# A change to a kernel

A Trainium2 kernel in raw Bass. Each change is traced through the code before it is run; then its result is given, and at the end why.

## The inputs

From the reference program:

~~~python
D_MODEL = 1024
BATCH = 1
SEQ = 256
DEPTH = 2
HEAD_DIM = 64
A_Q_HEADS = 8
A_KV_HEADS = 2
A_BLOCK = 128
WINDOW = 128
ROPE_THETA = 10000.0
B_HEADS = 8
GRID_W = 64
NA_MAX_KH = 8
NA_KW = 16
NA_QBLOCK_W = 16
NA_SPAN_W = 2 * NA_KW
A_Q_DIM = A_Q_HEADS * HEAD_DIM
A_KV_DIM = A_KV_HEADS * HEAD_DIM
B_DIM = B_HEADS * HEAD_DIM
ATTN_IN = A_Q_DIM + 2 * A_KV_DIM + 3 * B_DIM
ATTN_OUT = A_Q_DIM + B_DIM
SSM_D_INNER = 2 * D_MODEL
SSM_HEAD_DIM = 64
SSM_HEADS = SSM_D_INNER // SSM_HEAD_DIM
SSM_GROUPS = 8
SSM_STATE = 128
SSM_CONV = 5
SSM_CHUNK = 128
SSM_CONV_DIM = SSM_D_INNER + 2 * SSM_GROUPS * SSM_STATE
SSM_IN = SSM_D_INNER + SSM_CONV_DIM + 2 * SSM_HEADS
D_FF = 4 * D_MODEL
DN_ALPHA = (2 * DEPTH) ** 0.25
DN_BETA = (8 * DEPTH) ** -0.25
LN_EPS = 1e-5
RMS_EPS = 1e-5
NEG_INF = -1e30
N_ATTN_LAYERS = (DEPTH + 1) // 2
N_SSM_LAYERS = DEPTH // 2
EPS = 1e-6
BLOCK_Q = 128
RET_HEADS = 4
RET_DK = 64
RET_DV = 128
RET_CHUNK = 128
FOX_HEADS = 4
FOX_DH = 128
MLA_HEADS = 4
def setup_inputs(seed=0):
    out = dict(first_inputs(seed))
    for name, value in second_inputs(seed + 1).items():
        if name != "x":
            out[name + "_2"] = value
    return out
def setup_inputs(seed=0):
    import zlib
    import numpy as np
    out = dict(_drawn_inputs(seed))
    spreads = {}
    factors = {'attn_sink': 8.0,
     'attn_rpb': 5.934,
     'ssm_conv_b': 3.34,
     'ssm_D': 3.925,
     'mla_q_norm_g_2': 8.0,
     'mla_kv_norm_g_2': 5.379,
     'gate_b_2': 8.0,
     'router_grp_b_2': 5.941,
     'router_exp_b_2': 8.0}
    for name, (base, spread) in spreads.items():
        noise = np.random.default_rng([zlib.crc32(name.encode()), seed]).standard_normal(out[name].shape)
        drawn = base * np.exp(spread * noise) if base else spread * noise
        out[name] = __import__('jax').numpy.asarray(drawn.astype(out[name].dtype))
    for name, factor in factors.items():
        out[name] = (out[name] * factor).astype(out[name].dtype)
    return out
~~~

## The kernel

This version passes the check below. Parts that the changes do not touch are left out, as marked.

~~~python
from contextlib import ExitStack
import numpy as np
import concourse.bass as bass
from concourse import mybir
F32 = mybir.dt.float32
I32 = mybir.dt.int32
ALU = mybir.AluOpType
ACT = mybir.ActivationFunctionType
AX = mybir.AxisListType.X
P = 128
T = 256
D = 1024
# ... lines 13 to 16 left out
CAP = 64
# ... lines 18 to 26 left out
    def at(self, *key):
        if self.counting:
            return []
        return self.known[key]
class Counted:
    def then_inc(self, sem, n=1):
        return self
# ... lines 34 to 45 left out
    def wait_ge(self, *events):
        need = {}
        for ev in events:
            for sem, value in ev if isinstance(ev, list) else [ev] if ev else []:
                need[sem] = max(need.get(sem, 0), value)
        for sem, value in need.items():
            if self.past.get(sem, 0) < value:
                self.past[sem] = value
                self.e.wait_ge(self.sems[sem], value)
    def then_inc(self, ins, *keys):
        self.n[self.sem] = self.n.get(self.sem, 0) + 1
        ins.then_inc(self.sems[self.sem], 1)
        ev = (self.sem, self.n[self.sem])
        for key in keys:
            self.board.put(key if isinstance(key, tuple) else (key,), ev)
        return ev
# ... lines 62 to 68 left out
    def mm(self, o, lhsT, rhs, start, stop):
        return self.e.matmul(o, lhsT=lhsT, rhs=rhs, start=start, stop=stop, skip_group_check=True)
    def act(self, o, i, func, bias=0.0, scale=1.0, acc=None):
        if acc is None:
            return self.e.activation(o, i, func, bias=bias, scale=scale)
        return self.e.activation(o, i, func, bias=bias, scale=scale, accum_out=acc)
# ... lines 75 to 80 left out
    def tt(self, o, a, b, op):
        return self.e.tensor_tensor(o, a, b, op)
    def cp(self, o, i):
        if self.name == "act":
            return self.e.copy(o, i)
        return self.e.tensor_copy(o, i)
# ... lines 87 to 114 left out
    def get(self, *shape):
        n = 1
        for s in shape:
            n *= s
        a = self.ap[:, self.pos:self.pos + n]
        self.pos += n
        assert self.pos <= self.size, (self.pos, self.size)
        if len(shape) == 2:
            a = a.rearrange("p (a b) -> p a b", a=shape[0])
        if len(shape) == 3:
            a = a.rearrange("p (a b c) -> p a b c", a=shape[0], b=shape[1])
        return a
def build(nc, d, out, consts):
    with ExitStack() as ctx:
        board = Board()
        at = board.at
# ... lines 131 to 135 left out
        X = sb("X", [P, 2, D])[:, :, :]
# ... lines 137 to 140 left out
        C = {}
# ... lines 142 to 149 left out
        arena = Arena(sb("arena", [P, ASZ])[:, :], ASZ)
        arena.pos = ASZ - sum(consts[name] for name in FIRST)
# ... lines 152 to 164 left out
        for e in ("pe", "act", "dve", "pool"):
            for st in STAGES:
                sems[f"{e}_{st}"] = ctx.enter_context(nc.semaphore(f"s_{e}_{st}"))
# ... lines 168 to 207 left out
        def bank(pe, *key, hold=False):
            i, was = banks.take(key, hold)
            if was is not None:
                pe.wait_ge(at("read", *was))
            return psb[i]
        def ps_of(*key):
            return banks.of(key)
        def bcast(src):
            return src.partition_broadcast(P)
        def gemm_t1(pe, key, s, n, t, ready=None, kcs=8, xt=XT, mid=None):
            w = weights(s)
            ps = bank(pe, *key, t)
            pe.wait_ge(at("w", s), None if callable(ready) else ready)
            for c in range(kcs):
                if mid and c == kcs - 2:
                    mid()
                if callable(ready) and c % 2 == 0:
                    pe.wait_ge(ready(c))
# ... lines 226 to 244 left out
        def turn(pe, key, t, src_of, n, *events):
            for c0 in range(0, n, 4):
                ps = bank(pe, *key, t, c0)
                pe.wait_ge(*[ev(c0) if callable(ev) else ev for ev in events])
# ... lines 249 to 252 left out
                pe.then_inc(ins, (*key, t, c0))
        def turned(e, key, t, dst, n, done):
            for c0 in range(0, n, 4):
                m = min(4, n - c0)
                e.wait_ge(at(*key, t, c0))
                ins = e.cp(dst[:, c0:c0 + m, t * P:(t + 1) * P],
                           ps_of(*key, t, c0)[:, 0:m * P].rearrange("p (a b) -> p a b", a=m))
                e.then_inc(ins, ("read", *key, t, c0), *([done] if c0 + m == n else []))
        def keep_clock(pe, key, n):
            for i in range(n):
                ps = bank(pe, "idle", key, i)
                pe.then_inc(pe.mm(ps, C["ident"], C["tri"], True, True), ("read", "idle", key, i))
# ... lines 265 to 269 left out
        def rows_turned_act(act, n, t, g, b, *events):
            act.wait_ge(at("xt", n, t, 0), *events)
            for c in range(4):
                ins = act.act(XT[:, c, t * P:(t + 1) * P], ps_of("xt", n, t, 0)[:, c * P:(c + 1) * P], ACT.Identity,
                              scale=g[:, c:c + 1], bias=b[:, c:c + 1])
# ... lines 275 to 300 left out
        mcol = [small[:, 288 + 48 * l:336 + 48 * l].rearrange("p (a c) -> p a c", a=6) for l in range(2)]
# ... lines 302 to 380 left out
        arena.pos = 0
# ... lines 382 to 415 left out
        def attn_pe(pe):
# ... lines 417 to 495 left out
            def between(what):
                for j in what:
                    if j < 10:
                        proj(j)
                    else:
                        out_a(j - 10)
# ... lines 502 to 518 left out
        def attn_act(act):
# ... lines 520 to 535 left out
            def exps(h):
# ... lines 537 to 540 left out
                for t in range(2):
                    act.then_inc(act.act(p_[:, t * T:(t + 1) * T], s[:, t * T:(t + 1) * T], ACT.Exp,
                                         bias=sm[:, 2 + t:3 + t], acc=sm[:, 4 + t:5 + t]), ("aexp", h))
                    if h < 8:
                        act.then_inc(act.act(sm[:, 6 + t:7 + t], sinkb[:, h:h + 1], ACT.Exp, bias=sm[:, 2 + t:3 + t]),
# ... lines 546 to 554 left out
            def between(what):
                for j in what:
                    if j < 10:
                        proj(j)
# ... lines 559 to 570 left out
        def attn_dve(v):
# ... lines 572 to 588 left out
            def scores(h):
                s, sm = a_s[h % 4], a_st[h % 4]
                if h < 8:
                    bias = C["maska"]
                else:
                    bias = abias[:, h - 8, :]
# ... lines 595 to 598 left out
                k = v.then_inc(v.stt(s, ps_of("as", h), 0.125, bias, ALU.mult, ALU.add), ("read", "as", h))
# ... lines 600 to 695 left out
        def mlp_pe(pe, l, n, hT, h0, acc, turn_0, sA, sB):
            for s in range(8):
                if s == 0:
                    for t in range(2):
                        gemm_t1(pe, ("m1", l, s), ("m1", l, s), 512, t, lambda c: at("XT two", n, t, c),
                                mid=None if t else lambda: turn_rows(pe, n, 1, X, at("x", n, 1)))
# ... lines 702 to 745 left out
        def mlp_act(act, l, hT, h0, sU):
            for t in range(2):
                act.wait_ge(at("m1", l, 0, t))
                act.then_inc(act.act(h0[:, t, :], ps_of("m1", l, 0, t), ACT.Relu), ("relu 0", l, t),
                             ("read", "m1", l, 0, t))
            for s in range(1, 8):
                for fp in range(2):
                    act.wait_ge(at("m1", l, s, fp))
                    act.then_inc(act.act(hT[:, 4 * s + 2 * fp:4 * s + 2 * fp + 2, :], two(ps_of("m1", l, s, fp)),
# ... lines 755 to 835 left out
        arena.pos = 0
# ... lines 837 to 846 left out
        def keep_mod(pool, l):
# ... lines 848 to 852 left out
            pool.landed(pool.e.dma_start(mcol[l], dmod[l].rearrange("(a x) n -> a (x n)", x=2)
                                         .rearrange("a (q c) -> q a c", c=8)), "mod", ("mcol", l))
            pool.landed(pool.e.dma_start(rcol[l], dmod[l].rearrange("(a x) n -> a (x n)", x=2)[3:5]
                                         .rearrange("a (c q) -> q a c", c=8),
                                            allow_slow_non_contiguous=True), "mod", ("mcol", l))
        def gate_rows(pool, l, i, *events):
            pool.wait_ge(at("mod", l), *events)
            pool.landed(pool.e.dma_start(GATE[i], bcast(dmod[l][2 * i:2 * i + 2, :].rearrange("a n -> (a n)")
                                                             .unsqueeze(0))), "mod", ("MOD", l, i))
        def gain_dve(v, l):
            for j in range(2):
                g = mcol[l][:, 1 + 3 * j, :]
                v.wait_ge(at("mcol", l), at("lncol"))
# ... lines 866 to 890 left out
        arena.pos = 0
# ... lines 892 to 904 left out
        arena.pos = s_pos
# ... lines 906 to 1063 left out
        def ssm_act(act):
# ... lines 1065 to 1073 left out
            for n, i in enumerate(CONV):
# ... lines 1075 to 1081 left out
                for q in range(2):
                    act.then_inc(act.act(v_[:, q, :], u[:, q, 0:T], ACT.Identity, scale=prm[:, f0 + q, 0:1],
                                         bias=prm[:, f0 + q, 5:6]), ("conv0", i, q))
                if n == 0:
# ... lines 1086 to 1089 left out
                    act.then_inc(act.act(aa, aa, ACT.Ln, bias=1.0), "dt log")
                else:
                    conv_out(n - 1)
                if n == 8:
                    act.wait_ge(at("arow mm"))
                    act.then_inc(act.cp(arow[0:32, :], ps_of("arow")[0:32, 0:T]), "arow", ("read", "arow"))
                    act.then_inc(act.act(arow[32:64, :], ps_of("arow")[32:64, 0:T], ACT.Copy, scale=-1.0), "arow",
# ... lines 1097 to 1105 left out
            def exps(i):
                E = s_E[i % 3]
                act.wait_ge(at("least", i), at("cols"))
                for o in range(2):
                    h = 2 * i + o
                    act.then_inc(act.act(E[:, o, 0:T], E[:, o, 0:T], ACT.Exp, bias=ncol[:, 0, h:h + 1]), ("exp", i))
                    act.then_inc(act.act(E[:, o, T:512], E[:, o, T:512], ACT.Exp, bias=bcol[:, 1, h:h + 1]), ("exp", i))
# ... lines 1113 to 1115 left out
            def norm_b(g):
                r = xcT[:, 2 * g, :]
                act.wait_ge(at("sn", g))
                k = act.then_inc(act.act(r, ps_of("sn", g)[:, 0:T], ACT.Ln, scale=1.0 / 256, bias=epst),
                                 ("read", "sn", g))
                act.wait_ge(k)
                act.then_inc(act.act(r, r, ACT.Exp, scale=-0.5), ("yr", g))
# ... lines 1123 to 1138 left out
        def ssm_dve(v):
# ... lines 1140 to 1150 left out
            def scale_x(g):
                for t in range(2):
                    pv_ = ps_of("sx", t, g).rearrange("p (h x) -> p h x", h=8)
                    v.wait_ge(at("sx", t, g))
                    for o, dr in ((xF, 0), (xB, 1)):
                        ov = o[:, t, g * 512:(g + 1) * 512].rearrange("p (h x) -> p h x", h=8)
                        dv_ = dtt[:, t, dr * 32 + g * 8:dr * 32 + g * 8 + 8].unsqueeze(2).to_broadcast([P, 8, 64])
# ... lines 1158 to 1165 left out
            for n, i in enumerate(CONV):
                conv(n, i)
                if n == 2:
# ... lines 1169 to 1173 left out
                    v.then_inc(v.tt(aa, dtt, ang.unsqueeze(1).to_broadcast([P, 2, 64]), ALU.mult), "a")
# ... lines 1175 to 1198 left out
            def weigh(i):
# ... lines 1200 to 1206 left out
                v.then_inc(v.tt(E[:, :, 0:512], E[:, :, 0:512], cb[:, 0:512].unsqueeze(1).to_broadcast([P, 2, 512]),
# ... lines 1208 to 1247 left out
        arena.pos = 0
# ... lines 1249 to 1252 left out
        MOD = arena.get(3, D)
# ... lines 1254 to 1257 left out
        arena.pos = xbase + 12 * T
# ... lines 1259 to 1277 left out
        def rms_rows(e, n, t, hh, x, c0=0, c1=8):
            e.wait_ge(at("rstd", n, t))
            o = hh[:, t, :].rearrange("p (c q) -> p q c", c=8)[:, :, c0:c1]
            i = x[:, t, :].rearrange("p (q c) -> p q c", c=8)[:, :, c0:c1]
            if e.name == "act":
                ins = e.act(o, i, ACT.Copy, scale=rs2[:, t:t + 1])
            else:
                ins = e.ts(o, i, rs2[:, t:t + 1], None, ALU.mult)
            e.then_inc(ins, *[("hh", n, t, c) for c in range(c0, c1, 4)])
        def turn_chunks(pe, n, t, hh):
            turn(pe, ("xt", n), t, lambda c: hh[:, t, c * P:(c + 1) * P], 8, lambda c0: at("hh", n, t, c0))
        def rms_turned(v, l, n, t):
            j = 3 * (1 - n % 2)
            rows_turned_dve(v, n, t, mcol[l][:, 1 + j, :], mcol[l][:, j, :], at("gain", l))
        def rms_turned_act(act, l, n, t):
            j = 3 * (1 - n % 2)
            rows_turned_act(act, n, t, mcol[l][:, 1 + j, :], mcol[l][:, j, :], at("gain", l))
# ... lines 1295 to 1366 left out
        arena.pos = xbase
# ... lines 1368 to 1378 left out
        arena.pos = work
# ... lines 1380 to 1397 left out
        arena.pos = after_misc
# ... lines 1399 to 1405 left out
        arena.pos = keep
        m_bufs = att_bufs()
        arena.pos = work
# ... lines 1409 to 1412 left out
        H2 = MOD[:, 0:2, :]
# ... lines 1414 to 1453 left out
        def causal_pe(pe, l, br, h, what, v_, bufs):
            sc, pr, pt, st = bufs
            k = (br, l)
            if what == "turn":
                ps = bank(pe, "ct", *k, h)
                pe.wait_ge(at("cp", *k, h))
                for (t, kc, c0) in CBL:
                    ins = pe.e.transpose(ps[:, kc * T + t * P:kc * T + (t + 1) * P], pr[h % 3][:, c0:c0 + P], C["ident"])
                pe.then_inc(ins, ("ct", *k, h))
            else:
                ps = bank(pe, "cv", *k, h)
                pe.wait_ge(at("cpt", *k, h), at("v", *k))
                hs = slice(h * P, h * P + P)
                pe.mm(ps[:, 0:T], v_[:, 0, hs], pt[h % 2][:, 0:T], True, False)
                pe.then_inc(pe.mm(ps[:, P:T], v_[:, 1, hs], pt[h % 2][:, T + P:2 * T], False, True), ("cv", *k, h))
        def causal_act(act, l, br, h, what, bufs):
            sc, pr, pt, st = bufs
            k = (br, l)
            if what == "exp":
# ... lines 1473 to 1475 left out
                for t, (o0, o1) in enumerate(CB):
                    act.then_inc(act.act(pr[h % 3][:, o0:o1], sc[h % 2][:, o0:o1], ACT.Exp,
                                         bias=st[h % 3][:, 2 + t:3 + t], acc=st[h % 3][:, 4 + t:5 + t]), ("cexp", *k, h))
# ... lines 1479 to 1489 left out
        def causal_dve(v, l, br, h, what, bufs):
            sc, pr, pt, st = bufs
            k_ = (br, l)
            if what == "scores":
                s, sm = sc[h % 2], st[h % 3]
                v.wait_ge(at("cs", *k_, h))
                if h >= 2:
                    v.wait_ge(at("cexp", *k_, h - 2))
                k = v.then_inc(v.stt(s[:, 0:384], ps_of("cs", *k_, h)[:, 0:384], 1.0, C["cm"], ALU.mult, ALU.add),
                               ("read", "cs", *k_, h))
# ... lines 1500 to 1516 left out
        def mix_pe(pe, l, nn):
# ... lines 1518 to 1537 left out
            for i in range(2):
                pe.wait_ge(at("rT", l))
                ps = [bank(pe, "rs", l, 2 * i + j) for j in range(2)]
                for k0 in range(2):
                    for j in range(2):
                        p0 = slice(64 * j, 64 * j + 64)
# ... lines 1544 to 1547 left out
                for h in (2 * i, 2 * i + 1):
                    gap(h)
                    s_ = r_s[h % 2]
                    hs = slice(h * P, h * P + P)
                    pe.wait_ge(at("rsm", l, h), at("rv ready", l))
# ... lines 1553 to 1568 left out
            def fox_scores(h):
                F = f_F[h]
                ps = bank(pe, "cs", 1, l, h)
                pe.wait_ge(at("fqk ready", l), at("F", l))
# ... lines 1573 to 1576 left out
                pe.then_inc(pe.mm(ps[:, P:384], LE, F[:, P:384], False, True), ("cs", 1, l, h))
# ... lines 1578 to 1620 left out
            def mla_scores(i):
                pe.wait_ge(at("mla ready", l))
                ps = [bank(pe, "cs", 2, l, 2 * i + j) for j in range(2)]
                for t in range(2):
# ... lines 1625 to 1627 left out
                    for j in range(2):
                        p0 = slice(64 * j, 64 * j + 64)
                        ins = pe.mm(ps[j][:, (0, P)[t]:(P, 384)[t]], qpT[p0, i, t * P:(t + 1) * P], kpT[p0, 0, 0:(t + 1) * P],
                                    False, True)
                        if t:
                            pe.then_inc(ins, ("cs", 2, l, 2 * i + j))
# ... lines 1634 to 1649 left out
            def turn_x(t, n):
                turn(pe, ("xr", l, n), t, lambda c: X[:, t, n * 512 + c * P:n * 512 + (c + 1) * P], 4,
# ... lines 1652 to 1660 left out
            def out(t, n, **between):
                ps = bank(pe, "ob", l, t, n)
                pe.wait_ge(at("w", ("ow", l, n)))
                for c in range(8):
                    if f"before_{c}" in between:
                        between[f"before_{c}"]()
# ... lines 1667 to 1674 left out
            keep_clock(pe, ("rows", l), 1)
            turn_x(1, 1)
            keep_clock(pe, ("turned", l), 1)
            router(1, 1)
            keep_clock(pe, ("logits", l), 2)
        def x_turned(e, l, t, n):
            e.wait_ge(at("xr", l, n, t, 0))
            ins = e.cp(XT[:, 4 * n:4 * n + 4, t * P:(t + 1) * P],
                       ps_of("xr", l, n, t, 0).rearrange("p (a b) -> p a b", a=4))
            e.then_inc(ins, ("xrT", l, t, n), ("read", "xr", l, n, t, 0))
        def mix_act(act, l, nn):
            act.stage(f"mix{l}")
            def gap(n):
                what, q = fill(l, n)
                if what == "gate":
                    act.wait_ge(at("g", l, q), at("ngb", l))
                    act.then_inc(act.act(gT[:, q, :], ps_of("g", l, q)[:, 0:T], ACT.Exp, bias=gb[:, q:q + 1], scale=-1.0),
                                 ("gexp", l, q), ("read", "g", l, q))
            act.wait_ge(at("rv", l, 0))
            act.then_inc(act.cp(rv[:, 0, :], ps_of("rv", l, 0)), ("rv ready", l), ("read", "rv", l, 0))
            for t in range(2):
                act.wait_ge(at("rg", l, t))
                act.then_inc(act.act(rg[:, t, :], ps_of("rg", l, t), ACT.Silu), ("rg ready", l), ("read", "rg", l, t))
# ... lines 1698 to 1703 left out
            for fp in range(2):
                act.wait_ge(at("fq", l, fp))
                act.then_inc(act.act(fqT[:, 2 * fp:2 * fp + 2, :], two(ps_of("fq", l, fp)), ACT.Copy, scale=FS),
                             ("fqk ready", l), ("read", "fq", l, fp))
            act.wait_ge(at("fk", l, 0))
            act.then_inc(act.cp(fkT[:, 0:2, :], two(ps_of("fk", l, 0))), ("fqk ready", l), ("read", "fk", l, 0))
            act.wait_ge(at("misc", l, 0))
            act.then_inc(act.cp(misc[:, 0, :], ps_of("misc", l, 0)[:, 0:452]), ("misc ready", l), ("read", "misc", l, 0))
# ... lines 1712 to 1714 left out
            act.then_inc(act.act(lt_, lt_, ACT.Ln, bias=1.0), ("lf log", l))
            act.wait_ge(at("misc ready", l))
# ... lines 1717 to 1738 left out
            for h in range(0, 4, 2):
                act.wait_ge(at("qn", l, h))
                act.then_inc(act.act(qnT[:, h:h + 2, :], two(ps_of("qn", l, h)), ACT.Copy, scale=MS), ("mla ready", l),
                             ("read", "qn", l, h))
            act.wait_ge(at("kn", l, 0))
            act.then_inc(act.cp(knT[:, 0:2, :], two(ps_of("kn", l, 0))), ("mla ready", l), ("read", "kn", l, 0))
            act.wait_ge(at("vm", l, 0))
            act.then_inc(act.cp(vM[:, 0, :], ps_of("vm", l, 0)), ("v", 2, l), ("read", "vm", l, 0))
            for t in range(2):
                turned(act, ("qpT", l), t, qpT, 2, ("mla ready", l))
            gap(17)
            act.wait_ge(at("mla ready", l))
# ... lines 1751 to 1761 left out
            square_act(act, nn + 1, 0, H2, X, at("rows", nn + 1, 0))
            x_turned(act, l, 0, 1)
            x_turned(act, l, 1, 0)
            square_act(act, nn + 1, 1, H2, X, at("rows", nn + 1, 1))
        def mix_dve(v, l, nn):
# ... lines 1767 to 1786 left out
            v.then_inc(v.cp(rv[:, 1, :], ps_of("rv", l, 1)), ("rv ready", l), ("read", "rv", l, 1))
# ... lines 1788 to 1806 left out
            for t in range(2):
# ... lines 1808 to 1811 left out
                v.wait_ge(k, at("rg ready", l))
# ... lines 1813 to 1818 left out
            v.then_inc(v.cp(fkT[:, 2:4, :], two(ps_of("fk", l, 1))), ("fqk ready", l), ("read", "fk", l, 1))
            v.wait_ge(at("misc", l, 1))
            v.then_inc(v.cp(misc[:, 1, :], ps_of("misc", l, 1)[:, 0:452]), ("misc ready", l), ("read", "misc", l, 1))
            v.wait_ge(at("misc ready", l), at("fox_fb", l))
            k = v.then_inc(v.tt(lf, misc[:, :, 0:4], fbb.unsqueeze(1).to_broadcast([P, 2, 4]), ALU.add))
# ... lines 1824 to 1860 left out
            for t in range(2):
                kv = kpt[:, t, :].rearrange("p (c x) -> p c x", c=2)
                v.wait_ge(k)
                k = rope(v, misc[:, t, 388:452].unsqueeze(1), 1, ctab[:, t * 64:t * 64 + 64],
# ... lines 1865 to 1873 left out
            v.then_inc(v.cp(knT[:, 2:4, :], two(ps_of("kn", l, 2))), ("mla ready", l), ("read", "kn", l, 2))
            v.wait_ge(at("vm", l, 1))
            v.then_inc(v.cp(vM[:, 1, :], ps_of("vm", l, 1)), ("v", 2, l), ("read", "vm", l, 1))
            for t in range(2):
                turned(v, ("kpT", l), t, kpT, 1, ("mla ready", l))
            gap(17)
            v.wait_ge(at("mla ready", l))
# ... lines 1881 to 1890 left out
            v.wait_ge(at("rw", l), at("mcol", l), at("lncol"))
# ... lines 1892 to 1894 left out
            v.then_inc(v.tt(rwg, rw, g.unsqueeze(2).to_broadcast([P, 8, 36]), ALU.mult), ("rwg", l))
            k = v.then_inc(v.tt(rws, rw, rcol[l][:, 0, :].unsqueeze(2).to_broadcast([P, 8, 36]), ALU.mult))
# ... lines 1897 to 1921 left out
            for t in range(2):
                for n in range(2):
                    o = m_o[n]
                    hs = slice(n * 512, (n + 1) * 512)
# ... lines 1926 to 1935 left out
                rms_rows(v, nn + 1, t, H2, X)
            logits(1)
        def mix_pool(pool, l, nn):
            pool.stage(f"mix{l}")
            if l:
                gate_rows(pool, 1, 2, at("free", last_over_gate[0]))
                gate_rows(pool, 1, 5, at("xy ready", 0, NP - 1, 1))
# ... lines 1943 to 1946 left out
            pool.landed(pool.e.dma_start(gq[:, 256:384], bcast(d["mla_kv_g"][l:l + 1, :])), "mla_g", ("mla_g", l))
            rstd(pool, rs8, at("rvar", l), ("rrstd", l))
            pool.wait_ge(at("yT", l, 0))
            pool.landed(pool.e.dma_start(fbb, bcast(d["fox_fb"][l:l + 1, :])), "fox_fb", ("fox_fb", l))
            rstd(pool, rs_q, at("mq var", l), ("mq rstd", l))
# ... lines 1952 to 1964 stand in the diff
        pwt = [pwt2[:, k * P:(k + 1) * P] for k in range(2)]
        xr = arena.get(D)
        xg = arena.get(8, P)
        x_s = arena.get(512)
# ... lines 1969 to 1972 left out
        arena.pos = x_h_at
# ... lines 1974 to 1977 left out
        ptok = {NP - 2: pg.rearrange("p t s -> p (t s)"), NP - 1: pwt2}
# ... lines 1979 to 1987 left out
        g_h = xg.rearrange("p a b -> p (a b)").rearrange("p (a b) -> p a b", a=4)
# ... lines 1989 to 1996 left out
        def general_pe(pe, l):
            w1v, w3v, w2v = general_views()
            for t in range(2):
                for c in range(8):
                    ins = pe.e.transpose(psb[2 * t + c // 4][:, c % 4 * P:(c % 4 + 1) * P], H2[:, t, c * P:(c + 1) * P],
# ... lines 2002 to 2025 left out
        def general_act(act, l):
            act.wait_ge(at("gen xt", l))
            for t in range(2):
                for c in range(8):
                    ins = act.act(XT[:, c, t * P:(t + 1) * P], psb[2 * t + c // 4][:, c % 4 * P:(c % 4 + 1) * P],
                                  ACT.Identity, scale=mcol[l][:, 4, c:c + 1], bias=mcol[l][:, 3, c:c + 1])
# ... lines 2032 to 2047 left out
        def general_pool(pool, l):
            pool.landed(pool.e.dma_start(X, dkeep[l]), f"gen{l}_x", ("gen x", l))
            pool.wait_ge(at("gen x", l))
            for e in range(NE):
# ... lines 2052 to 2056 left out
                for t in range(2):
                    pool.wait_ge(at("gen y", l, e, t, 0), at("gen y", l, e, t, 1))
                    o, y = g_a[:, t, :], g_y[:, t, :]
                    if e == 0:
                        ins = pool.ts(o, y, wc[:, t, 0:1], None, ALU.mult)
                    else:
                        k = pool.then_inc(pool.ts(y, y, wc[:, t, e:e + 1], None, ALU.mult))
# ... lines 2064 to 2116 left out
            general(pool, l, flag_reg(pool, l), general_pool)
            rms_pool(pool, nn)
        def moe_pe(pe, l, nn):
            pe.stage(f"moe{l}")
            ps = bank(pe, "grank", l)
# ... lines 2122 to 2141 stand in the diff
                for t in range(2):
                    ins = pe.e.transpose(ps[:, t * P:(t + 1) * P], pg[:, t, :], C["ident"])
# ... lines 2144 to 2152 stand in the diff
                pe.wait_ge(at("pw", l, i))
                if i not in ptok:
                    ins = pe.e.transpose(ps[:, 0:P], pw, C["ident"])
                else:
                    pe.wait_ge(at("pgt ready", l, NG - 1))
                    ins = pe.mm(ps[:, 0:T], pw, pgt, True, True)
                pe.then_inc(ins, ("pwt", l, i))
            def inner(i, nm):
                ps = bank(pe, nm, l, i)
# ... lines 2162 to 2168 stand in the diff
                        ins = pe.mm(ps[64 * j:64 * j + 64, :], xg[:, c, 64 * j:64 * j + 64], w[j][:, c, :], c == 0,
                                    c == 7)
                pe.then_inc(ins, (nm, l, i), ("free", (nm, l, i, 0)), ("free", (nm, l, i, 1)))
            def turn_h(i):
                ps = bank(pe, "xht", l, i)
# ... lines 2174 to 2177 left out
            def outer(i):
                ps = [bank(pe, "xy", l, i, n) for n in range(2)]
                w = [weights(("exp_w2", l, i, j)) for j in range(2)]
                pe.wait_ge(at("xht ready", l, i), at("w", ("exp_w2", l, i, 0)), at("w", ("exp_w2", l, i, 1)))
# ... lines 2182 to 2202 left out
            def combine(i, n):
# ... lines 2204 to 2206 left out
                pe.wait_ge(at("pwt ready", l, i), at("xy ready", l, i, n))
                pe.then_inc(pe.mm(ys[n], pwt[i % 2], x_y[:, n * 512:(n + 1) * 512], i % 4 == 0, i in LAST),
                            ("xc", l, i, n))
            def scatter(g):
                for n in range(2):
                    pe.wait_ge(at("pgt ready", l, g), at("yg", l, g, n))
                    for t in range(2):
                        ps = bank(pe, "xo", l, g, t, n)
                        pe.then_inc(pe.mm(ps, pgt[:, t * P:(t + 1) * P], x_y[:, n * 512:(n + 1) * 512], True, True),
                                    ("xo", l, g, t, n))
            def to_tokens(i, n, ts_):
                g = NG + i - (NP - 2)
                pe.wait_ge(at("pwt ready", l, i), at("xy ready", l, i, n))
                for t in ts_:
# ... lines 2221 to 2233 stand in the diff
                    ins = pe.mm(rank[:, o], C["ones"], x[:, t, :], t == 0, t == 1)
            pe.then_inc(ins, ("counts", l))
            banks.drop(("rank", l))
            ys = [bank(pe, "ys", l, n, hold=True) for n in range(2)]
# ... lines 2238 to 2252 stand in the diff
                    scatter(NG - 1)
                inner(i, "exp_w3")
                if i == 0:
                    turn_w(0)
                    gather(1, 0)
# ... lines 2258 to 2280 left out
            for n in range(2):
                banks.drop(("ys", l, n))
            general(pe, l, reg, general_pe)
            if l == 0:
                turn_chunks(pe, nn, 0, hrows)
# ... lines 2286 to 2299 stand in the diff
                    if g:
                        act.wait_ge(at("xg", l, 4 * g - 1, 4))
                    act.then_inc(act.cp(xr[:, n * 512:(n + 1) * 512], ps_of("xr", l, g, n)), ("xr ready", l, g, n),
                                 ("read", "xr", l, g, n))
            group_rows(0)
# ... lines 2305 to 2307 left out
            for i in range(NP):
# ... lines 2309 to 2313 left out
                if i % 4 == 3 and i + 1 < NP:
                    group_rows(i // 4 + 1)
# ... lines 2316 to 2318 left out
                act.then_inc(act.cp(x_ht, ps_of("xht", l, i).rearrange("p (a b) -> p a b", a=4)),
                             ("xht ready", l, i), ("read", "xht", l, i))
# ... lines 2321 to 2331 left out
        def moe_dve(v, l, nn):
            v.stage(f"moe{l}")
            def bc2(x, n):
                return x.to_broadcast([P, 2, n])
            def best(x, n, many, mask, k, *done):
                w = pw[:, 0:2 * n * n].rearrange("p (t a b) -> p t a b", t=2, a=n)
                v.wait_ge(k)
                k = v.then_inc(v.tt(w, x.unsqueeze(2).to_broadcast([P, 2, n, n]), x.unsqueeze(3).to_broadcast([P, 2, n, n]),
                                    ALU.subtract))
                v.wait_ge(k)
                least = C["beats"].rearrange("p (a b) -> p a b", a=8)[:, 0:n, 0:n]
                k = v.then_inc(v.tt(w, w, least.unsqueeze(1).to_broadcast([P, 2, n, n]), ALU.is_gt))
                v.wait_ge(k)
                k = v.then_inc(v.red(mask, w, ALU.add))
                v.wait_ge(k)
                return v.then_inc(v.ts(mask, mask, many - 0.5, None, ALU.is_lt), *done)
            def four(x):
                return x.rearrange("p t (g e) -> p t g e", g=4)
            def per_group(x):
                return x.unsqueeze(3).to_broadcast([P, 2, 4, 8])
            def per_expert(x):
                return x.unsqueeze(2).to_broadcast([P, 2, 4, 8])
            def groups():
                v.wait_ge(at("grank", l), at("gm", l))
                v.then_inc(v.stt(gcode, ps_of("grank", l)[:, 0:8].rearrange("p (t g) -> p t g", t=2), 1.0, gm, ALU.add,
                                 ALU.mult), ("gcode", l), ("read", "grank", l))
# ... lines 2358 to 2369 stand in the diff
                    v.wait_ge(at("xo", l, g - 1, 1, 1))
                v.then_inc(v.cp(pgt, ps_of("pgt", l, g)[:, 0:T]), ("pgt ready", l, g), ("read", "pgt", l, g))
            k = best(lg[:, :, 0:4], 4, 1, gm, at("lg", l), ("gm", l))
            v.wait_ge(k)
# ... lines 2374 to 2384 stand in the diff
            def places(i):
                j = 2 * (i % 4)
                v.wait_ge(at("gc in", l, i // 4))
                if i >= 1:
# ... lines 2389 to 2402 stand in the diff
                    if i == NP - 1:
                        v.wait_ge(at("xc", l, i - 2, 1))
                    v.then_inc(v.cp(ptok[i], ps_of("pw", l, i)[:, 0:T]), ("pwt ready", l, i), ("read", "pw", l, i))
                    return
# ... lines 2407 to 2413 stand in the diff
            v.wait_ge(k)
            v.then_inc(v.tt(ex[:, :, 0:4], lg[:, :, 0:4], bc2(s4[:, :, 0:1], 4), ALU.subtract), ("ex", l))
            v.then_inc(v.tt(ex[:, :, 4:12], sel, bc2(s4[:, :, 1:2], 8), ALU.subtract), ("ex", l))
            v.wait_ge(at("counts", l))
            v.then_inc(v.red(small[:, 170:171], ps[:, 64:96], ALU.max), ("read", "rank", l))
            k = v.then_inc(v.red(s4[:, 0, 9:10], ps[:, 96:100], ALU.max), ("read", "rank", l))
            v.wait_ge(k)
            k = v.then_inc(v.stt(small[:, 170:171], s4[:, 0, 9:10], CAP / P, small[:, 170:171], ALU.mult, ALU.max))
            v.wait_ge(k)
            v.then_inc(v.ts(flag[:, l:l + 1], small[:, 170:171], float(CAP), None, ALU.is_gt), ("flag", l))
# ... lines 2424 to 2431 left out
            k = v.then_inc(v.tt(pr_, pr_, m1, ALU.mult))
# ... lines 2433 to 2441 left out
            v.then_inc(v.tt(four(wc), per_group(gm), per_expert(pr_), ALU.mult), ("wc", l))
# ... lines 2443 to 2453 left out
            def rows_out(i, n):
                hs = slice(n * 512, (n + 1) * 512)
# ... lines 2456 to 2461 left out
                    v.wait_ge(at("xc", l, i - 1, n))
                if i in ptok:
                    ins = v.tt(x_y[:, hs], ps_of("xy", l, i, n), GATE[5][:, hs], ALU.mult)
                else:
# ... lines 2466 to 2480 stand in the diff
                        weigh(i + 1)
                if i % 4 == 1:
                    group_turned(i // 4)
                if i == NP - 2:
# ... lines 2485 to 2523 left out
        def end_dve(v):
            v.stage("end")
            for t in range(2):
                rms_var(v, 9, t)
                v.wait_ge(at("rstd", 9, t), at("gb", "final"))
                for n in range(2):
                    hs = slice(n * 512, (n + 1) * 512)
                    v.then_inc(v.stt(X[:, t, hs], X[:, t, hs], rs2[:, t:t + 1], GATE[2][:, hs], ALU.mult, ALU.mult),
                               ("out", t, n))
        def end_sp(sp):
            for t in range(2):
                for n in range(2):
                    hs = slice(n * 512, (n + 1) * 512)
# ... lines 2537 to 2620 left out
def constants():
# ... lines 2622 to 2643 left out
    for h in range(4):
# ... lines 2645 to 2648 left out
        m1 = np.where(q1 >= i, np.exp(lg * np.maximum(q1 - i, 0)), 0.0)
        dm.append(np.concatenate([m0, m1], 1) * 0.125)
# ... lines 2651 to 2675 left out
def kernel(**inputs):
# ... lines 2677 to 2687 left out
    cs = _np.clip(c_ - 8, 0, 48)
    ok = (c_[None, :] >= cs[:, None]) & (c_[None, :] < cs[:, None] + 16)
# ... lines 2690 to 2693 left out
    bias = rp[:, idx.reshape(-1)].reshape(8, 2, P, T)
    a["attn_bias"] = _np.ascontiguousarray(bias.transpose(2, 0, 1, 3)).reshape(-1)
# ... lines 2696 to 2698 left out
    cw = g["ssm_conv_w"][0].reshape(5, 32, P).transpose(2, 1, 0)
    cb = g["ssm_conv_b"][0].reshape(32, P).T[:, :, None]
    a["ssm_conv"] = _np.concatenate([cw, cb], 2).reshape(P, 192)
# ... lines 2702 to 2744 left out
~~~

## The check

Each version is built for the chip and then run in the instruction-level simulator with its race detector on. The run must end, and the outputs must be finite and agree with the reference within bounds. A version can fail by a data race, a semaphore race, a deadlock, NaN or inf, wrong values, a read of memory that it has not written, or a refusal by the build. The simulator fills memory that was never written with NaN and refuses most reads of bytes that still belong to an earlier tile.

## Change 1, to the kernel above

~~~diff
--- before.py
+++ after.py
@@ -1952,13 +1952,15 @@
             rstd(pool, rs_k, at("mkv var", l), ("mkv rstd", l))
             rms_pool(pool, nn + 1)
         arena.pos = xbase + 2 * SLAB
-        code, msk, wc = arena.get(2, 32), arena.get(2, 32), arena.get(2, 32)
+        cw = arena.get(2, 2, 32)
+        code, wc = cw[:, :, 0, :], cw[:, :, 1, :]
+        msk = arena.get(2, 32)
         gcode, gm = arena.get(2, 4), arena.get(2, 4)
         lg = arena.get(2, 36)
         m1, sel = arena.get(2, 8), arena.get(2, 8)
         pg = arena.get(2, P)
         pgt = arena.get(T)
-        cs = arena.get(16)
+        cs = arena.get(2, 8)
         psel = arena.get(P)
         pw = arena.get(P)
         pwt2 = arena.get(2 * P)
@@ -2122,20 +2124,23 @@
             pe.wait_ge(at("gm", l))
             pe.mm(ps[:, 0:8], C["lt"], gm.rearrange("p t g -> p (t g)"), True, False)
             pe.then_inc(pe.mm(ps[:, 4:8], C["ones"], gm[:, 0, :], False, True), ("grank", l))
-            def group_rows(g, mid=None):
+            def group_rows(g, n, between=None):
                 pe.wait_ge(at("pg", l, g))
-                for n in range(2):
-                    if n and mid:
-                        mid()
-                    ps = bank(pe, "xr", l, g, n)
-                    for t in range(2):
-                        ins = pe.mm(ps, pg[:, t, :], H2[:, t, n * 512:(n + 1) * 512], t == 0, t == 1)
-                    pe.then_inc(ins, ("xr", l, g, n))
-            def group_cols(g, name, x):
+                ps = bank(pe, "xr", l, g, n)
+                for t in range(2):
+                    if t and between:
+                        between()
+                    ins = pe.mm(ps, pg[:, t, :], H2[:, t, n * 512:(n + 1) * 512], t == 0, t == 1)
+                pe.then_inc(ins, ("xr", l, g, n))
+            def group_cols(g, name):
                 ps = bank(pe, name, l, g)
-                pe.wait_ge(at("code" if name == "gc" else "wc", l))
+                pe.wait_ge(at("code", l) if name == "gc" else at("wc", l))
+                if name == "gcw":
+                    pe.wait_ge(at("code", l))
+                k = {"gc": slice(0, 1), "gw": slice(1, 2), "gcw": slice(0, 2)}[name]
                 for t in range(2):
-                    ins = pe.mm(ps[:, 0:8], pg[:, t, :], x[:, t, 8 * g:8 * g + 8], t == 0, t == 1)
+                    ins = pe.mm(ps[:, 0:16].rearrange("p (k e) -> p k e", k=2)[:, k, :], pg[:, t, :],
+                                cw[:, t, k, 8 * g:8 * g + 8], t == 0, t == 1)
                 pe.then_inc(ins, (name, l, g))
             def turn_g(g):
                 ps = bank(pe, "pgt", l, g)
@@ -2144,9 +2149,11 @@
                 pe.then_inc(ins, ("pgt", l, g))
             def gather(i, c0):
                 pe.wait_ge(at("psel", l, i), at("xr ready", l, i // 4, c0 // 4))
-                ps = bank(pe, "xg", l, i, c0)
-                for c in range(c0, c0 + 4):
-                    ins = pe.mm(ps[:, (c - c0) * P:(c - c0 + 1) * P], xr[:, c * P:(c + 1) * P], psel, True, True)
+                if c0 % 4 == 0:
+                    bank(pe, "xg", l, i, c0)
+                ps = ps_of("xg", l, i, c0 // 4 * 4)
+                for c in range(c0, c0 + (4 if i else 2)):
+                    ins = pe.mm(ps[:, c % 4 * P:(c % 4 + 1) * P], xr[:, c * P:(c + 1) * P], psel, True, True)
                 pe.then_inc(ins, ("xg", l, i, c0))
             def turn_w(i):
                 ps = bank(pe, "pw", l, i)
@@ -2162,7 +2169,7 @@
                 w = [weights((nm, l, i, j)) for j in range(2)]
                 pe.wait_ge(at("w", (nm, l, i, 0)), at("w", (nm, l, i, 1)))
                 for c in range(8):
-                    pe.wait_ge(at("xg ready", l, i, c // 4 * 4))
+                    pe.wait_ge(at("xg ready", l, i, c // 4 * 4 if i else c // 2 * 2))
                     if c == 4 and i == NP - 1 and nm == "exp_w3":
                         pe.wait_ge(at("w half", (nm, l, i, 0)), at("w half", (nm, l, i, 1)))
                     for j in range(2):
@@ -2221,13 +2228,13 @@
                     ps = bank(pe, "xo", l, g, t, n)
                     pe.then_inc(pe.mm(ps, ptok[i][:, t * P:(t + 1) * P], x_y[:, n * 512:(n + 1) * 512], True, True),
                                 ("xo", l, g, t, n))
-            keep_clock(pe, ("mask", l), 1)
+            group_rows(0, 0)
             rank = bank(pe, "rank", l, hold=True)
             pe.wait_ge(at("msk", l))
             pe.mm(rank[:, 0:64], C["lt"], msk.rearrange("p t e -> p (t e)"), True, False)
             pe.then_inc(pe.mm(rank[:, 32:64], C["ones"], msk[:, 0, :], False, True), ("rank", l))
-            group_rows(0, lambda: group_cols(0, "gc", code))
-            for c0 in (0, 4):
+            group_rows(0, 1, lambda: group_cols(0, "gc"))
+            for c0 in (0, 2, 4, 6):
                 gather(0, c0)
             for x, o in ((msk, slice(64, 96)), (gm, slice(96, 100))):
                 for t in range(2):
@@ -2238,15 +2245,15 @@
             for i in range(NP):
                 inner(i, "exp_w1")
                 if i == 0:
-                    group_cols(0, "gw", wc)
+                    group_cols(0, "gw")
                 elif i == 1:
                     reg = flag_reg(pe, l)
                 if i % 4 == 1:
                     turn_g(i // 4)
                 elif i % 4 == 3 and i + 1 < NP:
-                    group_rows(i // 4 + 1)
-                    group_cols(i // 4 + 1, "gc", code)
-                    group_cols(i // 4 + 1, "gw", wc)
+                    for n in range(2):
+                        group_rows(i // 4 + 1, n)
+                    group_cols(i // 4 + 1, "gcw")
                 if i == NP - 2:
                     for n in range(2):
                         combine(i - 1, n)
@@ -2286,14 +2293,14 @@
         def moe_act(act, l, nn):
             act.stage(f"moe{l}")
             def turned_x(i):
-                for c0 in (0, 4):
+                for c0 in (0, 4) if i else (0, 2, 4, 6):
                     act.wait_ge(at("xg", l, i, c0))
                     if i >= 1:
                         act.wait_ge(at("exp_w3", l, i - 1))
-                    for c in range(c0, c0 + 4):
-                        ins = act.act(xg[:, c, :], ps_of("xg", l, i, c0)[:, (c - c0) * P:(c - c0 + 1) * P], ACT.Identity,
-                                      scale=mcol[l][:, 4, c:c + 1], bias=mcol[l][:, 3, c:c + 1])
-                    act.then_inc(ins, ("xg ready", l, i, c0), ("read", "xg", l, i, c0))
+                    for c in range(c0, c0 + (4 if i else 2)):
+                        ins = act.act(xg[:, c, :], ps_of("xg", l, i, c // 4 * 4)[:, c % 4 * P:(c % 4 + 1) * P],
+                                      ACT.Identity, scale=mcol[l][:, 4, c:c + 1], bias=mcol[l][:, 3, c:c + 1])
+                    act.then_inc(ins, ("xg ready", l, i, c0), ("read", "xg", l, i, c0 // 4 * 4))
             def group_rows(g):
                 for n in range(2):
                     act.wait_ge(at("xr", l, g, n))
@@ -2358,12 +2365,16 @@
             def group_places(g):
                 v.wait_ge(at("gcode", l))
                 if g:
-                    v.wait_ge(at("xr", l, g - 1, 1), at("gc", l, g - 1), at("gw", l, g - 1), at("pgt", l, g - 1))
+                    v.wait_ge(at("xr", l, g - 1, 1), at("pgt", l, g - 1),
+                              *([at("gcw", l, g - 1)] if g > 1 else [at("gc", l, 0), at("gw", l, 0)]))
                 v.then_inc(v.tt(pg, C["iota"].unsqueeze(1).to_broadcast([P, 2, P]),
                                 gcode[:, :, g:g + 1].to_broadcast([P, 2, P]), ALU.is_equal), ("pg", l, g))
-            def group_cols(g, name, o):
+            def group_cols(g, name):
                 v.wait_ge(at(name, l, g))
-                v.then_inc(v.cp(cs[:, o:o + 8], ps_of(name, l, g)[:, 0:8]), (name + " in", l, g), ("read", name, l, g))
+                k = {"gc": slice(0, 1), "gw": slice(1, 2), "gcw": slice(0, 2)}[name]
+                v.then_inc(v.cp(cs[:, k, :], ps_of(name, l, g)[:, 0:16].rearrange("p (k e) -> p k e", k=2)[:, k, :]),
+                           *([("gc in", l, g)] if name != "gw" else []), *([("gw in", l, g)] if name != "gc" else []),
+                           ("read", name, l, g))
             def group_turned(g):
                 v.wait_ge(at("pgt", l, g))
                 if g:
@@ -2374,11 +2385,11 @@
             k = v.then_inc(v.tt(four(tm), four(lg[:, :, 4:36]), per_group(gm), ALU.mult))
             v.wait_ge(k)
             k = v.then_inc(v.red(sel, tm.rearrange("p t (g e) -> p t e g", g=4), ALU.add))
-            k = best(sel, 8, 2, m1, k)
-            v.wait_ge(k)
-            v.then_inc(v.tt(four(msk), per_group(gm), per_expert(m1), ALU.mult), ("msk", l))
             groups()
             group_places(0)
+            k = best(sel, 8, 2, m1, k)
+            v.wait_ge(k)
+            v.then_inc(v.tt(four(msk), per_group(gm), per_expert(m1), ALU.mult), ("msk", l))
             ps = ps_of("rank", l)
             v.wait_ge(at("rank", l))
             v.then_inc(v.stt(code, ps[:, 0:64].rearrange("p (t e) -> p t e", t=2), 1.0, msk, ALU.add, ALU.mult), ("code", l))
@@ -2389,14 +2400,14 @@
                     v.wait_ge(at("xg", l, i - 1, 4), at("pw", l, i - 1))
                 v.then_inc(v.tt(psel.rearrange("p (e s) -> p e s", e=2),
                                 C["iota"][:, 0:CAP].unsqueeze(1).to_broadcast([P, 2, CAP]),
-                                cs[:, j:j + 2].unsqueeze(2).to_broadcast([P, 2, CAP]), ALU.is_equal), ("psel", l, i))
+                                cs[:, 0, j:j + 2].unsqueeze(2).to_broadcast([P, 2, CAP]), ALU.is_equal), ("psel", l, i))
             def weigh(i):
-                j = 8 + 2 * (i % 4)
+                j = 2 * (i % 4)
                 v.wait_ge(at("psel", l, i), at("gw in", l, i // 4))
                 if i >= 1:
                     v.wait_ge(at("pwt", l, i - 1))
                 v.then_inc(v.tt(pw.rearrange("p (e s) -> p e s", e=2), psel.rearrange("p (e s) -> p e s", e=2),
-                                cs[:, j:j + 2].unsqueeze(2).to_broadcast([P, 2, CAP]), ALU.mult), ("pw", l, i))
+                                cs[:, 1, j:j + 2].unsqueeze(2).to_broadcast([P, 2, CAP]), ALU.mult), ("pw", l, i))
             def weights_turned(i):
                 v.wait_ge(at("pwt", l, i))
                 if i in ptok:
@@ -2407,7 +2418,7 @@
                 if i >= 2:
                     v.wait_ge(at("xc", l, i - 2, 1))
                 v.then_inc(v.cp(pwt[i % 2], ps_of("pw", l, i)[:, 0:P]), ("pwt ready", l, i), ("read", "pw", l, i))
-            group_cols(0, "gc", 0)
+            group_cols(0, "gc")
             places(0)
             v.then_inc(v.red(s4[:, :, 0:1], lg[:, :, 0:4], ALU.max))
             k = v.then_inc(v.red(s4[:, :, 1:2], sel, ALU.max))
@@ -2466,15 +2477,14 @@
                     ins = v.cp(x_y[:, hs], ps_of("xy", l, i, n))
                 v.then_inc(ins, ("xy ready", l, i, n), ("read", "xy", l, i, n))
             ys = [ps_of("ys", l, n) for n in range(2)]
-            group_cols(0, "gw", 8)
+            group_cols(0, "gw")
             weigh(0)
             for i in range(NP):
                 if i >= 1:
                     for n in range(2):
                         rows_out(i - 1, n)
                 if i % 4 == 3 and i + 1 < NP:
-                    group_cols(i // 4 + 1, "gc", 0)
-                    group_cols(i // 4 + 1, "gw", 8)
+                    group_cols(i // 4 + 1, "gcw")
                 if i + 1 < NP:
                     places(i + 1)
                     if i:
~~~

### Trace

1. The hunks, in order.
- Arena: `code` and `wc` become slices of `cw` [2,2,32]; `cs` becomes [2,8]. The float total is unchanged (192 and 16).
- PE `group_rows(g, n, between)`: one half per call; `between` runs between the t=0 and t=1 matmuls.
- PE `group_cols`: new name "gcw", output `ps[:, 0:16]` viewed [2,8].
- PE `gather`: for i=0, four calls of 2 chunks; a bank is taken only at c0=0 and 4.
- `inner`: for i=0 it waits on "xg ready" keys 0,2,4,6.
- PE prologue: `group_rows(0, 0)` replaces `keep_clock`, ahead of "rank".
- PE loop: one "gcw" call replaces "gc" and "gw".
- ACT `turned_x`: four pieces for i=0, reading the shared banks.
- DVE: `group_places` waits, `group_cols`, `groups()` and `group_places(0)` moved ahead of the second `best`, and new `cs` indices.

2. Layout. `cw[:, t, 0, :]` is `code[:, t, :]` and `cw[:, t, 1, :]` is `wc[:, t, :]`. `four(wc)` splits only the last dimension, so the t stride of 64 is expressible. `cs[:, 0, j:j+2]` is the old `cs[:, j:j+2]`, and `cs[:, 1, j:j+2]` is the old `cs[:, 8+j:8+j+2]`. Same bytes, same values.

3. "gcw". For g=1 the moving operand is `cw[:, t, 0:2, 8:16]` and the output is PSUM columns 0..15 as [2,8]. `start` is set at t=0 and `stop` at t=1. PE waits on both `at("wc", l)` and `at("code", l)`. DVE copies 16 columns into `cs[:, 0:2, :]` and publishes "gc in" and "gw in" together. For "gw" at g=0, the matmul writes columns 8..15 and DVE reads `[:, 1:2, :]`, the same eight columns, so no unwritten PSUM is read. `group_places(1)` waits on ("gc",l,0) and ("gw",l,0); `group_places(2)` waits on ("gcw",l,1). Each of those keys is published by PE, which together with the wait on ("pgt", l, g - 1) covers the readers of `pg`.

4. Does `between` break the open accumulation group? ("xr",l,0,1) starts at t=0, "gc" takes its own bank through `bank(pe, name, l, g)`, then t=1 adds. The Trainium skill, page "PSUM — Partial Sum Buffer", says a first matmul clears the written-bits of its own bank only. The "xr" bank is not `hold`; the body of `banks.take` is left out, so whether it could hand out that bank again is not decided here. A different bank leaves the sum intact.

5. Does the reorder deadlock? DVE: "gm", `groups()` waits on "grank" (PE needs only "gm"), then "pg", "msk", a wait on "rank", then "code". PE: "grank", `group_rows(0,0)` waits on "pg", "rank" waits on "msk", "gc" waits on "code". Every wait points back to an earlier producer. `best(sel, 8, 2, m1, k)` still receives the `k` of the `sel` reduction, since `groups` and `group_places` leave `k` alone, and they do not touch the scratch `pw`. PE reads `H2` behind its waits on "gm" and "pg", which DVE publishes after its `rms_rows` has written `H2`. No cycle is visible.

6. `gather` for i=0, run by hand.
- c0=0: takes bank A under ("xg",l,0,0); c=0,1 write columns 0..255; increments ("xg",l,0,0).
- c0=2: no `bank` call; `ps_of("xg", l, 0, 0)` is A again; waits only `at("psel", l, 0), at("xr ready", l, 0, 0)`, both already passed; c=2,3 write columns 256..511; increments ("xg",l,0,2).
- c0=4: takes bank B; waits on ("xr ready",l,0,1); c=4,5 write columns 0..255.
- c0=6: B again, columns 256..511, with no new wait.

For i≥1, c0 is 0 or 4 and the four chunks fill one bank before the single increment, as before.

7. `turned_x(0)` on ACT.
- c0=0: `act.wait_ge(at("xg", l, 0, 0))`, then c=0,1 read A columns 0..255.
- c0=2: waits on ("xg",l,0,2), reads A columns 256..511.
- c0=4 and 6: the same on B.

The increment for ("xg",l,0,0) is attached to the c=1 matmul. Once it fires, ACT starts reading A on all 128 partitions. Is PE's write of c=2,3 into A ordered against that read? PE's only waits in `gather(0, 2)` are "psel" and "xr ready". The wait on `at("read", *was)` lives inside `bank`, which c0=2 skips. ACT does not wait for ("xg",l,0,2) before its first two reads. So matmuls c=2,3 stream into A directly behind c=1 while ACT is released to read A. Nothing orders the two in either direction.

8. Are disjoint columns enough? The Trainium skill, page "PSUM — Partial Sum Buffer", states that two engines on one bank and quadrant collide even at different addresses, that a TensorE write against a ScalarE read raises the collision error with disjoint columns, and that PSUM must be guarded by bank and quadrant. Both accesses span partitions 0..127, so all four quadrants overlap. In the version before the change, each bank got its four matmuls, one increment, and only then ACT's reads. The split removes that. The same unordered pair appears on B between ACT's c=4,5 reads and PE's c=6,7 writes, and again for l=1. This is a PSUM bank conflict with no ordering.

9. The "read" key. ACT publishes ("read","xg",l,0,0) twice, at c0=0 and c0=2. `board.put` is left out. Other keys, such as ("rg ready", l), are published several times in the printed code and waited on as a list, where `wait_ge` takes the maximum per semaphore; reuse of A then waits for the later read. That leaves step 8 untouched.

10. `inner(0, ...)`: c=0..7 map to keys 0,0,2,2,4,4,6,6, each published after the activation that writes the pair `xg[:, c, :]`, `xg[:, c+1, :]`. `places(1)` waits on ("xg",l,0,4), while `gather(0, 6)` also reads `psel`; it also waits on ("pw",l,0), which follows `weigh(0)` and "gw in", and PE issues "gw" after `gather(0, 6)` with matmuls completing in order. `psel` is therefore safe. ACT's `at("xg", l, 4 * g - 1, 4)` concerns i=3,7,… and is unchanged.

11. Weighing. Layout, "gcw", the reorder and the `xg` waits close on printed lines. The one fault that stands is the PE write of A columns 256..511 in `gather(0, 2)` against ACT's read of A columns 0..255, unordered on every schedule, met in the first MoE stage and repeated on bank B. The values themselves would agree in a functional sense, so the forecast is that the race detector reports a PSUM bank conflict first.

Verdict before the run: it fails with a data race (chance of passing: 14 in 100).

### Result

The version failed with a data race.

~~~text
PsumBankConflict: PSUM bank conflict (core 0): Activation READ(ps5) and the earlier PE WRITE(ps5) both use PSUM bank 5, partitions 0-31, and nothing orders them: the earlier instruction is PE instruction #2420 and engine Activation is only synchronized with PE instructions through #2418.
Prior Instruction I-3817 :  PE Matmult out=[dt.float32@ps5_set+384:[[512, 128], [1, 128]]] in=[dt.float32@arena_set+14304:[[32072, 128], [1, 128]], dt.float32@arena_set+15200:[[32072, 128], [1, 128]]] start_tensor_calc=True stop_tensor_calc=True tile_size=(128, 128) tile_position=(0, 0)  update:S[s_pe_moe0]++1
Current Instruction I-13617 : ACT Activation wait:S[s_pe_moe0]>=6 out=[dt.float32@arena_set+15840:[[32072, 128], [1, 128]]] in=[dt.float32@ps5_set:[[512, 128], [1, 128]], dt.float32@small_set+312:[[512, 128], [1, 1]], dt.float32@small_set+320:[[512, 128], [1, 1]], 0] func=ActivationFunctionType.Identity 
~~~

## Trying a fix

Steps 7 and 8 name it: `ps5` is bank A; PE #2420, columns from 384, is chunk 3 of `gather(0, 2)`. Activation, reading chunk 0 (scale at 320), is ordered only through #2418, chunk 1. Each piece needs its own bank and "read" key, which keeps the early start.

~~~diff
--- before.py
+++ after.py
@@ -2150,7 +2150,5 @@
             def gather(i, c0):
                 pe.wait_ge(at("psel", l, i), at("xr ready", l, i // 4, c0 // 4))
-                if c0 % 4 == 0:
-                    bank(pe, "xg", l, i, c0)
-                ps = ps_of("xg", l, i, c0 // 4 * 4)
+                ps = bank(pe, "xg", l, i, c0)
                 for c in range(c0, c0 + (4 if i else 2)):
                     ins = pe.mm(ps[:, c % 4 * P:(c % 4 + 1) * P], xr[:, c * P:(c + 1) * P], psel, True, True)
@@ -2299,7 +2297,7 @@
                         act.wait_ge(at("exp_w3", l, i - 1))
                     for c in range(c0, c0 + (4 if i else 2)):
-                        ins = act.act(xg[:, c, :], ps_of("xg", l, i, c // 4 * 4)[:, c % 4 * P:(c % 4 + 1) * P],
+                        ins = act.act(xg[:, c, :], ps_of("xg", l, i, c0)[:, c % 4 * P:(c % 4 + 1) * P],
                                       ACT.Identity, scale=mcol[l][:, 4, c:c + 1], bias=mcol[l][:, 3, c:c + 1])
-                    act.then_inc(ins, ("xg ready", l, i, c0), ("read", "xg", l, i, c0 // 4 * 4))
+                    act.then_inc(ins, ("xg ready", l, i, c0), ("read", "xg", l, i, c0))
             def group_rows(g):
                 for n in range(2):
~~~

Each increment of `gather(0, c0)` now follows the last write of its bank's piece, and `bank` makes any reuse wait for that piece's read. Two more banks are taken per layer while "rank" is held. The earlier keys have readers that need no later PE work, so a deadlock is unlikely, though the body of `banks.take` is left out. A second fault hidden behind the first, in "gcw" or the reordered DVE work, is the remaining risk. Chance of passing: 85 in 100.

The patched version passed the check.

The run confirms that one bank and one "read" key per piece close the conflict for both layers in the simulator; the patched version was not run on a chip. It cures the fault and keeps the four pieces, `between`, the reorder and "gcw". It costs two more bank takes per layer, each of which may wait for an earlier read. The two hunks were run only together, and the deadlock forecast rested on the left-out `banks.take`.

## Why change 1 failed

The rule that decides the case comes from the Trainium skill, "PSUM — Partial Sum Buffer": PSUM is guarded by bank and quadrant, and disjoint columns give no protection. A chip would be harmed whenever the accesses overlap, because that page reports status 1004 and mostly wrong data for colliding reads. Before the change, each call of `gather` took its own bank and put its one increment after the fourth matmul, ahead of any read.

The trace in hindsight. Steps 6 to 8 decided it. The repeat on bank B and for l=1 was not reached, since the check stopped at the first conflict; the patched version removes it as well. Steps 4 and 9 rested on left-out lines (`banks.take`, `board.put`). The patched version keeps `between`, the reorder and "gcw", so in the simulator the doubts of steps 4 and 5 are cleared. Step 9's twice-published "read" key is gone in the patched version.

To carry over. When one PSUM fill is split into pieces with an increment each so that another engine can start early, check that no later piece writes the bank and quadrant being read. Disjoint columns give no protection. Either the pieces lie in different banks or different quadrants, or the read and the later write are ordered: the reader waits for the last write, or the later write waits for the read.
